# A change to a kernel

A Trainium2 kernel in raw Bass. Each change is traced through the code before it is run; then its result is given, and at the end why.

## The inputs

From the reference program:

~~~python
D_MODEL = 1024
BATCH = 1
SEQ = 512
DEPTH = 2
CHUNK = 64
N_MIXERS = 2
N_A = (DEPTH + 1) // 2
N_B = DEPTH // 2
D_RNN = D_MODEL
RG_BLOCKS = 4
RG_BW = D_RNN // RG_BLOCKS
CONV_W = 4
RG_C = 8.0
SB_HEADS = 16
SB_HEAD_DIM = D_MODEL // SB_HEADS
Q_BLOCK = 128
D_FF = int(math.ceil(8 * D_MODEL / 3 / 256) * 256)
RMS_EPS = 1e-6
GRID_W = 64
HEAD_DIM = 64
BLOCK = 128
A_HEADS = 8
A_KV = 2
B_HEADS = 8
B_KV = 2
WINDOW = 128
C_HEADS = 16
NA_ROWS = 8
NA_COLS = 16
MEM_LEN = 256
M_HEADS = 4
M_HEAD_DIM = 128
MEM_W = M_HEADS * M_HEAD_DIM
REL_BUCKETS = 32
REL_MAX_DIST = 128
ROPE_THETA = 10000.0
EPS = 1e-6
MIX_EVEN = A_HEADS * HEAD_DIM + B_HEADS * HEAD_DIM + MEM_W
MIX_ODD = C_HEADS * HEAD_DIM + MEM_W
SPLIT_EVEN = [A_HEADS * HEAD_DIM, A_KV * HEAD_DIM, A_KV * HEAD_DIM,
              B_HEADS * HEAD_DIM, B_KV * HEAD_DIM, B_KV * HEAD_DIM,
              MEM_W, MIX_EVEN]
IN_EVEN = sum(SPLIT_EVEN)
IN_ODD = sum(SPLIT_ODD)
N_EVEN = (DEPTH + 1) // 2
def setup_inputs(seed=0):
    out = dict(first_inputs(seed))
    for name, value in second_inputs(seed + 1).items():
        if name != "x":
            out[name + "_2"] = value
    return out
def setup_inputs(seed=0):
    import zlib
    import numpy as np
    out = dict(_drawn_inputs(seed))
    spreads = {}
    factors = {'norm_mix_g': 3.058,
     'norm_ffn_g': 2.798,
     'a_b_r': 8.0,
     'a_b_i': 8.0,
     'final_g': 2.829,
     'norm_gain_2': 5.211,
     'mem_norm_gain_2': 8.0,
     'q_norm_a_2': 8.0,
     'k_norm_a_2': 8.0,
     'sink_b_2': 8.0,
     'rel_bias_2': 3.503}
    for name, (base, spread) in spreads.items():
        noise = np.random.default_rng([zlib.crc32(name.encode()), seed]).standard_normal(out[name].shape)
        drawn = base * np.exp(spread * noise) if base else spread * noise
        out[name] = __import__('jax').numpy.asarray(drawn.astype(out[name].dtype))
    for name, factor in factors.items():
        out[name] = (out[name] * factor).astype(out[name].dtype)
    return out
~~~

## The kernel

This version passes the check below. Parts that the changes do not touch are left out, as marked.

~~~python
import math
from contextlib import ExitStack
import numpy as np
import concourse.bass as bass
from concourse import mybir
ACT = mybir.ActivationFunctionType
ALU = mybir.AluOpType
AX = mybir.AxisListType
F32 = mybir.dt.float32
F32R = mybir.dt.float32r
P = 128
S = 512
# ... lines 13 to 49 left out
def wait(eng, sem, value):
    if not isinstance(value, int) or value > 0:
        eng.wait_ge(sem, value)
STICK, GQA, WIN, MEMA, NBR = "stick", "gqa", "win", "mem", "nbr"
SEGS = [("stick", STICK, 8), ("gqa", GQA, 4), ("win", WIN, 4), ("mem0", MEMA, 2), ("nbr", NBR, 8), ("mem1", MEMA, 2)]
STEP0, OUT0, IN0, NRM0, NM0 = {}, {}, {}, {}, {}
_g = _o = _i = _r = _m = 0
for _s, _kind, _n in SEGS:
    STEP0[_s], OUT0[_s], IN0[_s], NRM0[_s], NM0[_s] = _g, _o, _i, _r, _m
    _m += 8 * _n * (_kind in (GQA, MEMA))
    _g += 8 * _n
    _o += _n * (2 if _kind == MEMA else 1)
    _i += 8 * _n * {STICK: 2, WIN: 0, NBR: 0}.get(_kind, 1)
    _r += 8 * _n * {STICK: 0, WIN: 2}.get(_kind, 1)
# ... lines 64 to 80 left out
EVEN_KIND.update({u: "mq" for u in (17, 19, 21)})
def key_chunks(kind, b):
    if kind == STICK:
        return list(range(b + 1))
    if kind == GQA:
        return list(range(4))
    if kind == MEMA:
# ... lines 88 to 94 stand in the diff
def program(nc, a):
    with ExitStack() as ctx:
        def sb(name, shape, dt=F32):
            return ctx.enter_context(nc.sbuf_tensor(name, shape, dt))
        def sem(name):
            return ctx.enter_context(nc.semaphore(name))
        def dram(name, shape):
# ... lines 102 to 141 left out
        QT, KT, VT, Vn = part(0, 2, S), part(1024, 2, S), part(2048, 2, S), part(3072, 2, S)
        Pb = part(4096, 4, S)
        PT = part(6144, 2, 4 * S)
        KT2 = part(10240, 2, S)
# ... lines 146 to 156 left out
        band, relv = PT[0:8, 0, 2 * S:3 * S], PT[0:8, 0, 3 * S:4 * S]
        yt, xr, rf = acc, gx, rm
        ring = [QT[:, 0, :], QT[:, 1, :], sq[:, 0, :], sq[:, 1, :]]
        raw = [Pb[:, 0, :]] + ring
        head_col = part(12288, 5, 8)
        turned = [(ht[:, 0, :], Pb[:, 1, :]), (ht[:, 1, :], PT[:, 1, 0:S])] + 3 * [(ht[:, 0, :], ht[:, 1, :])]
        ps = [ctx.enter_context(nc.psum_tensor(f"ps{i}", [P, S], F32)) for i in range(2)]
# ... lines 164 to 169 stand in the diff
        w_hi, w_lo = sem("w_hi"), sem("w_lo")
        w_used = sem("w_used")
        taken = sem("taken")
        mem_in, v_in, k_in = [sem("mem_in0"), sem("mem_in1")], sem("v_in"), sem("k_in")
        x_in = [sem(f"x_in{m}") for m in range(KD)]
        c_in, rope_in, rel_in = sem("c_in"), sem("rope_in"), sem("rel_in")
        sq_ok, acc_ok = sem("sq_ok"), sem("acc_ok")
        ms_ok, std_ok, rc_ok, rs_ok, bc_ok = (sem(n) for n in ("ms_ok", "std_ok", "rc_ok", "rs_ok", "bc_ok"))
        sg_ok, sg2_ok, acc2_ok = sem("sg_ok"), sem("sg2_ok"), sem("acc2_ok")
        prod_ok = sem("prod_ok")
        hh_ok, h_ok, r_ok = sem("hh_ok"), sem("h_ok"), sem("r_ok")
        xr_ok, gfe_ok, th_ok = sem("xr_ok"), sem("gfe_ok"), sem("th_ok")
        s_gate, gs_ok, qs_ok = sem("s_gate"), sem("gs_ok"), sem("qs_ok")
        x_ok, xf_ok = sem("x_ok"), sem("xf_ok")
        s_silu, s_prod = sem("s_silu"), sem("s_prod")
        yh_ok, y_ok = sem("yh_ok"), sem("y_ok")
        lam_e, lam_ok, dv = sem("lam_e"), sem("lam_ok"), sem("dv")
        xe_ok, ge_ok, xc_ok, ri_mm = sem("xe_ok"), sem("ge_ok"), sem("xc_ok"), sem("ri_mm")
        ri_ok, at_ok, m2_ok, mult_ok = sem("ri_ok"), sem("at_ok"), sem("m2_ok"), sem("mult_ok")
        yr_ok, wri_in, a_ok, pad_ok = sem("yr_ok"), sem("wri_in"), sem("a_ok"), sem("pad_ok")
        t_s, t_nm, t_e, t_p, t_t, t_pt = (sem(n) for n in ("t_s", "t_nm", "t_e", "t_p", "t_t", "t_pt"))
        t_in, t_nr = sem("t_in"), sem("t_nr")
        t_av = sem("t_av")
        v_tp, v_ok = sem("v_tp"), sem("v_ok")
        sb_ok, yt_ok = sem("sb_ok"), sem("yt_ok")
        one_ok = sem("one_ok")
        qa_ms, qa_std, qa_rc, qa_rs, qa_bc, qa_qn, qa_sw, qa_t, q_ok, k_ok = (
            sem(n) for n in ("qa_ms", "qa_std", "qa_rc", "qa_rs", "qa_bc", "qa_qn", "qa_sw", "qa_t", "q_ok", "k_ok"))
        ka_own, kb_ok, rf_ok, ns_ok = sem("ka_own"), sem("kb_ok"), sem("rf_ok"), sem("ns_ok")
        rel_mm, rel_ok, rel_st = sem("rel_mm"), sem("rel_ok"), sem("rel_st")
        ew_in, en_in = [sem("ew_in0"), sem("ew_in1")], [sem("en_in0"), sem("en_in1")]
        em_ok = sem("em_ok")
        m_st = [sem(f"m_st{i}") for i in range(4)]
        m_in, fin = sem("m_in"), sem("fin")
# ... lines 204 to 207 left out
        def _(sp):
            def load(u, slot, src):
                wait(sp, w_lo, u - 1)
# ... lines 211 to 220 left out
            for name, kc, n in STREAM:
                u0, w, row = UNIT0[name], a[f"w{kc}"], row0.get(kc, 0)
# ... lines 223 to 237 left out
        def _(pool):
            for dst, src in ((ident[:, :], "ident"), (ones[:, :], "ones")):
                pool.dma_start(dst, a[src]).then_inc(c_in, 16)
            pool.wait_ge(mem_in[1], 16)
            for dst, src in ((consts[:, :, :], "consts"), (tri_free[:, :], "tri_free"), (nmask[:, :], "nmask")):
                pool.dma_start(dst, a[src]).then_inc(k_in, 16)
            pool.dma_start(scr[:, 9224:10248], a["wri"][0]).then_inc(wri_in, 16)
            def store_mem(i):
                layer, is_v, m = i // 8, (i // 4) % 2, i % 4
                if is_v:
                    pool.wait_ge(v_ok, i - 3 if i < 8 else i - 7)
                else:
                    pool.wait_ge(taken, i + 1)
                if is_v:
                    dst, src = d_memv[layer, :, :, m * P:(m + 1) * P], memO[:, i % 4, :].rearrange("p (c d) -> p c d", c=2)
                else:
                    dst, src = d_memk[layer, :, m, :], memO[:, i % 4, :]
                pool.dma_start(dst, src).then_inc(m_st[i % 4], 16)
# ... lines 256 to 325 left out
        def _(pe):
            def products(slot, bank, k, kc, rh, rl, n, first_k=0):
                hi, lo = Wh[:, slot, k * P:(k + 1) * P], Wl[:, slot, k * P:(k + 1) * P]
# ... lines 329 to 331 left out
            def unit(u, slot, bank, kc=KD, rh=Hh, rl=Hl, n=S, ready=None, after=None):
                pe.wait_ge(w_lo, u + 1)
                for k in range(kc):
                    if ready:
                        pe.wait_ge(ready[0], ready[1] + k + 1)
                    mm = products(slot, bank, k, kc, rh, rl, n)
                    if k == kc - 1:
                        mm.then_inc(w_used, 1)
# ... lines 340 to 348 left out
            def mean_square(name, n=S, later=False):
# ... lines 350 to 352 left out
                for c in range(n // P):
                    mm = pe.matmul(ps[6][:, c:c + 1], acc[:, c * P:(c + 1) * P], ones[:, 0:1], start=True, stop=True)
                mm.then_inc(ms_ok, 1)
                if not later:
                    spread(name, n)
            def spread(name, n=S, diag=rstd, bank=ps[6]):
                for c in range(n // P):
                    pe.wait_ge(rs_ok, ROOTS[name] + c + 1)
                    mm = pe.matmul(bank[:, c * P:(c + 1) * P], ones[:, :], diag[:, c * P:(c + 1) * P],
                                   start=True, stop=True)
                mm.then_inc(bc_ok, 1)
            def out_proj(name, kc, ybase):
                u0, x0, b0 = UNIT0[name], X0[name], OUT_BANK[name]
                if name in DOWNS:
                    wait(pe, x_ok, x0)
# ... lines 368 to 373 left out
            def begin(name, m, k0, k1):
                u, kc = UNIT0[name] + m, OUT_KC[name]
                if k0 == 0:
                    pe.wait_ge(w_lo, u + 1)
                for k in range(k0, k1):
                    pe.wait_ge(y_ok, OUT_Y[name] + k + 1)
                    mm = products(m, ps[m], k, kc, Yh, Yl, S)
                    if k == kc - 1:
                        mm.then_inc(w_used, 1)
            def ffn_in(name, chunks, p0, ready):
                u0 = UNIT0[name]
                def chunk(c, par):
                    wait(pe, s_prod, c + (p0 - 1))
# ... lines 387 to 390 left out
                else:
                    wait(pe, s_prod, p0 - 1)
                    first_units(u0, (ps[0], ps[2]), ready)
                chunk(1, 1)
                with pe.Fori(1, chunks // 2) as it:
                    for par in range(2):
                        chunk(2 * it + par, par)
            def transpose_v(vt, n, bank=ps[7]):
                for c in range(n):
                    mm = pe.transpose(bank[:, c * P:(c + 1) * P], vt[:, c * P:(c + 1) * P], ident[:, :])
# ... lines 401 to 422 stand in the diff
                for h in range(2):
                    for n in range(len(key_chunks(kind, block_of(kind, t)))):
                        mm = pe.transpose(tr[:, h, n * P:(n + 1) * P], Pb[:, 2 * (t % 2) + h, n * P:(n + 1) * P], ident[:, :])
                mm.then_inc(t_t, 2)
            def mem_scores(g, par, j, queries):
                wait(pe, t_e, g - 1)
                pe.matmul(sc[:, j % 2, 0:MEM], queries[:, (j % 4) * P:(j % 4 + 1) * P],
                          memKa[:, 2 * par + j // 4, :], start=True, stop=True).then_inc(t_s, 1)
            def mem_turn(g, j):
                pe.wait_ge(t_p, g + 1)
                wait(pe, t_pt, g - 1)
                for n in range(2):
                    mm = pe.transpose(tr[:, j % 2, n * P:(n + 1) * P], Pb[:, j % 4, n * P:(n + 1) * P], ident[:, :])
                mm.then_inc(t_t, 1)
            def values(g, par, h, o):
                pe.wait_ge(t_pt, g + 1)
                wait(pe, yt_ok, o)
                m = 2 * par + h
                for c in range(2):
                    mm = pe.matmul(ps[6][:, :], memVa[:, c, m * P:(m + 1) * P], PT[:, h, c * S:(c + 1) * S],
                                   start=(c == 0), stop=(c == 1), skip_group_check=True)
                mm.then_inc(t_av, 1)
            def values_pair(kind, g, par, o, grp, v_need):
                pe.wait_ge(t_pt, g + 1)
                pe.wait_ge(v_ok, v_need)
                wait(pe, yt_ok, o)
                for c in range(4):
                    q0, q1 = query_range(kind, c)
                    for h in range(2):
                        vb, off = {STICK: (par, h), NBR: (par, h), GQA: (0, grp), WIN: (1, grp)}[kind]
                        mm = pe.matmul(ps[6][64 * h:64 * h + 64, q0:q1],
                                       Vn[:, vb, c * P + 64 * off:c * P + 64 * off + 64], PT[:, h, c * S + q0:c * S + q1],
                                       start=(c == 0), stop=(c == 3), skip_group_check=True)
                        if c == 3:
                            mm.then_inc(t_av, 1)
            def pump(j, nu, u0, t0, slot0):
                for x in range(j * nu, (j + 1) * nu):
# ... lines 460 to 463 left out
                    mm = products((slot0 + q) % 2, ps[(slot0 + q) % 2], k, KD, Hh, Hl, S)
                    if k == 7:
                        mm.then_inc(w_used, 1)
# ... lines 467 to 476 left out
            for i in range(4, 12):
                pe.wait_ge(taken, i - 3)
                mem_unit(i, i % 4)
                if 5 <= i <= 8:
                    pe.wait_ge(taken, i)
                    wait(pe, v_ok, i - 5)
                    transpose_v(memV[(i - 1) % 2], 2)
            u0 = UNIT0["rg_in"]
            def gates(n):
# ... lines 486 to 488 left out
                if n == 0:
                    pe.wait_ge(v_ok, 4)
                for t in range(4):
                    for k in range(2):
                        mm = pe.matmul(ps[4 + t][:, :], wri[:, t // 2, k, (t % 2) * P:(t % 2 + 1) * P], xc[:, k, :],
                                       start=(k == 0), stop=(k == 1))
                    mm.then_inc(ri_mm, 1)
            for n in range(RB):
                for q in range(4):
                    if q < 2:
                        wait(pe, xe_ok, 2 * n + q - 1)
                    else:
                        wait(pe, gs_ok, 2 * n + q - 3)
# ... lines 502 to 510 left out
            def turn_mem(i):
                pe.wait_ge(taken, i + 1)
                pe.wait_ge(v_ok, max(4, i - 9))
# ... lines 514 to 537 left out
            def pairs8(seg, kind, name, nu, nv0):
                g0, o0, ub, tb = STEP0[seg], OUT0[seg], UNIT0[name], TAKEN0[name]
                pe.wait_ge(taken, tb)
                first_units(ub, ps, "mix1" if kind == STICK else "odd")
                plain_units(name, 2, 1)
                def pair(i, par, first, last):
                    n_pump = (0 if kind == STICK else 1) if last else nu
                    def pumped(j):
                        if n_pump:
                            pump(j, n_pump, nu * i + (ub + 3), nu * i + (tb + 3), (nu * par + 3) % 2)
                    for t in range(4):
# ... lines 549 to 561 stand in the diff
                        if not (first and t == 0):
                            turn(kind, g - 2, (t - 1) % 4)
                        pumped(2 * t + 1)
                pair(0, 0, True, False)
                with pe.Fori(0, 3) as it:
                    pair(2 * it + 1, 1, False, False)
                    pair(2 * it + 2, 0, False, False)
                pair(7, 1, False, True)
                g = g0 + 64
                if kind == STICK:
# ... lines 572 to 574 left out
                    values_pair(kind, g - 1, 1, o0 + 7, 0, nv0 + 8)
# ... lines 576 to 578 left out
                else:
                    end_pair(kind, g, o0 + 7, 0, nv0 + 8, name, 32)
            def end_pair(kind, g, o, grp, v_need, name, first_q):
# ... lines 582 to 584 left out
                for k in range(8):
                    mm = products(u % 2, ps[u % 2], k, KD, Hh, Hl, S)
                    if k == 5:
                        turn(kind, g - 2, 3)
                mm.then_inc(w_used, 1)
                values_pair(kind, g - 1, 1, o, grp, v_need)
# ... lines 591 to 631 left out
            def two_mean_squares():
                mean_square("final", later=True)
                pe.wait_ge(acc2_ok, KD)
                for c in range(4):
                    mm = pe.matmul(ps[7][:, c:c + 1], sg[:, c * P:(c + 1) * P], ones[:, 0:1], start=True, stop=True)
                mm.then_inc(ms_ok, 1)
            ub, tb = UNIT0["even_in"], TAKEN0["even_in"]
            pe.wait_ge(k_in, 48)
            def head_mean(r):
                pe.wait_ge(qs_ok, r + 1)
                for c in range(4):
                    mm = pe.matmul(ps[7][:, 8 * r + 2 * c:8 * r + 2 * c + 2], Pb[:, 2 + r % 2, c * P:(c + 1) * P],
                                   blk_mean[:, 0:P:DH], start=True, stop=True)
                mm.then_inc(qa_ms, 1)
            def head_spread(r, diag=rstd, bank=ps[7]):
                pe.wait_ge(qa_rs, r + 1)
                for c in range(4):
                    mm = pe.matmul(bank[:, c * P:(c + 1) * P], diag[:, c * P:(c + 1) * P], ident[:, :],
                                   start=True, stop=True)
                mm.then_inc(qa_bc, 1)
# ... lines 652 to 668 left out
            def turn_v():
                pe.wait_ge(rel_ok, 1)
                transpose_v(VT[:, 0, :], 4, ps[5])
# ... lines 672 to 679 left out
            pe.wait_ge(v_ok, 17)
            pe.wait_ge(k_ok, 1)
            pe.wait_ge(qa_std, 2)
            for i in range(8):
                kind = GQA if i < 4 else WIN
                first = 7 + 2 * i
                for t in range(4):
                    g = STEP0["gqa"] + 8 * i + 2 * t
                    if t == 0 and i < 4:
                        pe.wait_ge(q_ok, i + 1)
                    if t == 0 and i >= 4:
# ... lines 691 to 697 stand in the diff
                    if i < 3 and t == 1:
# ... lines 699 to 706 stand in the diff
                        turn(kind if t else (GQA if i <= 4 else WIN), g - 2, (t - 1) % 4)
                    pump(2 * t + 1, 2, ub + first, tb + first, first % 2)
            g = STEP0["mem0"]
            end_pair(WIN, g, OUT0["gqa"] + 7, 1, 18, "even_in", 23)
            mem_heads("mem0", "even_in", 20, "even_out")
            out_proj("even_out", MIXC, Y0["even"])
# ... lines 713 to 717 left out
        def _(act):
            def split(u, slot, kc):
# ... lines 720 to 722 left out
                wait(act, w_used, u - 1)
                act.activation(Wh[:, slot, 0:kc * P], Wr[:, slot, 0:kc * P], ACT.Copy).then_inc(w_hi, 1)
            def square(norm, m, src, n=S):
                wait(act, acc_ok, SQUARES[norm] + m - 1)
                act.activation(sq[:, m % 2, 0:n], src, ACT.Square).then_inc(sq_ok, 1)
            def root(norm, n=S):
                act.wait_ge(ms_ok, NORMS[norm] + 1)
                act.activation(root_col[:, 0, 0:n // P], ps[6][:, 0:n // P], ACT.Sqrt, bias=v_col("eps"),
                               scale=1.0 / D).then_inc(std_ok, 1)
            def row_scale(norm, dst=rt, bank=ps[6], n=S):
                act.wait_ge(bc_ok, NORMS[norm] + 1)
                act.activation(dst[:, 0:n], bank[:, 0:n], ACT.Copy).then_inc(r_ok, 1)
            def chunk_hi(dst, src, gain):
                act.activation(dst, src, ACT.Copy, scale=gain).then_inc(hh_ok, 1)
            def out_proj(name, norm):
                u0, x0 = UNIT0[name], X0[name]
                for m in range(KD):
# ... lines 740 to 742 left out
                    if norm:
# ... lines 744 to 750 left out
                        if norm == "final":
                            wait(act, acc2_ok, m - 1)
# ... lines 753 to 772 left out
                ffn_in(f"gu{layer}a", FFA, p0, y0, True)
                out_proj(f"down{layer}a", None)
                ffn_in(f"gu{layer}b", FFB, p0 + FFA, y0 + FFA)
                out_proj(f"down{layer}b", norm)
            def exps(kind, g, t, i=0):
                w = P * len(key_chunks(kind, block_of(kind, t)))
                if kind == STICK:
# ... lines 780 to 786 stand in the diff
                for h in range(2):
                    j, x = 2 * t + h, 2 * (t % 2) + h
                    if kind == GQA:
                        act.wait_ge(t_nm, NM0["gqa"] + (g - STEP0["gqa"]) + 2)
                        wait(act, t_t, g - 2)
                        act.activation(Pb[:, x, 0:w], sc[:, h, 0:w], ACT.Exp, bias=stat[:, 1, j:j + 1], scale=DH ** -0.5,
                                       accum_out=stat[:, 2, j:j + 1]).then_inc(t_e, 1)
                        continue
                    act.wait_ge(sb_ok, g + ((32 if kind == NBR else 0) - STEP0[kind] + h + 1))
                    if kind == WIN:
                        act.activation(stat[:, 4, j:j + 1], v_col("sink", 2 * i + h), ACT.Exp, bias=stat[:, 1, j:j + 1])
                    act.activation(Pb[:, x, 0:w], Pb[:, x, 0:w], ACT.Exp, bias=stat[:, 1, j:j + 1], scale=-1.0,
                                   accum_out=stat[:, 2, j:j + 1]).then_inc(t_e, 1)
            def copy_t(kind, g, t):
                b = block_of(kind, t)
                cs = key_chunks(kind, b)
                n = len(cs)
                act.wait_ge(t_t, g + 2)
                act.activation(PT.rearrange("p h (c q) -> p h c q", c=4)[:, :, cs[0]:cs[0] + n, b * P:(b + 1) * P],
                               tr[:, :, 0:n * P].rearrange("p h (c q) -> p h c q", c=n), ACT.Copy).then_inc(t_pt, 2)
            def mem_exps(seg, g, j):
                act.wait_ge(t_nm, NM0[seg] + (g - STEP0[seg]) + 1)
                wait(act, t_t, g - 3)
                act.activation(Pb[:, j % 4, 0:MEM], sc[:, j % 2, 0:MEM], ACT.Exp, bias=stat[:, 1, j:j + 1],
# ... lines 811 to 816 left out
            def y_hi(o, chunk):
                act.wait_ge(yt_ok, o + 1)
                act.activation(Yh[:, chunk, :], yt[:, :], ACT.Copy).then_inc(yh_ok, 1)
            def copy_v(nv, par, bank=ps[7]):
                act.wait_ge(v_tp, nv)
                act.activation(Vn[:, par, :], bank[:, :], ACT.Copy).then_inc(v_ok, 1)
# ... lines 823 to 837 left out
            def store_v(i):
                act.wait_ge(v_tp, (i - 3) if i < 8 else (i - 7))
                wait(act, m_st[i % 4], 16 * (i // 4))
                act.activation(memO[:, i % 4, :], ps[7 if i < 12 else 6 + i % 2][:, 0:MEM], ACT.Copy)                    .then_inc(v_ok, 1)
# ... lines 842 to 869 left out
            for n in range(RB):
# ... lines 871 to 881 left out
                for t in range(4):
                    act.wait_ge(ri_mm, 4 * n + t + 1)
                    act.activation((gr, gi)[t // 2][:, t % 2, :], ps[4 + t][:, :], ACT.Sigmoid,
                                   bias=v_col(("b_r", "b_i")[t // 2], 2 * n + t % 2)).then_inc(ri_ok, 1)
# ... lines 886 to 902 left out
            def take(tag, t, o=0):
                if tag == "gate":
                    act.wait_ge(taken, t)
                    wait(act, yt_ok, o)
                    act.activation(sg[:, :], gx[:, :], ACT.Tanh).then_inc(th_ok, 1)
            def square_head(r):
                act.wait_ge(taken, TAKEN0["even_in"] + (1, 2, 4, 5, 6)[r])
                wait(act, qa_ms, r - 1)
                act.activation(Pb[:, 2 + r % 2, :], raw[r], ACT.Square).then_inc(qs_ok, 1)
            def pairs8(seg, kind, name, nu, nv0, tags, y0):
                g0, o0, ub, tb = STEP0[seg], OUT0[seg], UNIT0[name], TAKEN0[name]
                norm = "mix1" if kind == STICK else "odd"
# ... lines 915 to 920 left out
                def pair(i, par, first, last):
                    n_pump = (0 if kind == STICK else 1) if last else nu
                    def pumped(j):
                        if last and kind == STICK and j == 0:
                            split(ub + 25, 1, KD)
                        for q in range(n_pump):
# ... lines 927 to 929 left out
                            if (8 * q + 7) // n_pump == j:
                                take("gate" if last else tags[q], nu * i + (tb + 3 + q + 1), i + o0)
                    for t in range(4):
                        g = 8 * i + (g0 + 2 * t)
                        exps(kind, g, t)
                        pumped(2 * t)
                        if t == 1:
                            wait(act, t_av, 2 * i + g0 // 4)
# ... lines 938 to 944 stand in the diff
                pair(0, 0, True, False)
                with act.Fori(0, 3) as it:
                    pair(2 * it + 1, 1, False, False)
                    pair(2 * it + 2, 0, False, False)
                pair(7, 1, False, True)
                copy_t(kind, g0 + 62, 3)
            def mem_heads(seg, name, first_q, y0):
                g0, o0 = STEP0[seg], OUT0[seg]
# ... lines 953 to 957 left out
                for i in range(2):
                    for j in range(8):
# ... lines 960 to 966 left out
                        if j in (3, 7) and g - 4 >= g0:
                            hd = 2 * i + (j - 7) // 4
                            y_hi(o0 + hd, 8 + hd)
                        for q in range(2):
# ... lines 971 to 973 left out
                            if 4 * q + 3 == j:
                                take("gate", TAKEN0[name] + first_q + 4 + 2 * i + q + 1, o0 + 2 * i + q)
# ... lines 976 to 989 left out
            def head_roots(r0, r1):
                act.wait_ge(qa_ms, r1)
                act.activation(head_col[:, r0:r1, :], ps[7][:, 8 * r0:8 * r1].rearrange("p (r c) -> p r c", c=8), ACT.Sqrt,
                               bias=v_col("eps")).then_inc(qa_std, 1)
# ... lines 994 to 1008 left out
            copy_v(17, 0, ps[5])
            act.wait_ge(ka_own, 1)
            other_half(KT, 0)
            other_half(KT, 1).then_inc(k_ok, 1)
# ... lines 1013 to 1017 left out
            for i in range(8):
                kind = GQA if i < 4 else WIN
                first = 7 + 2 * i
                o = OUT0["gqa"] + i
                def pumped(j):
                    for q in range(2):
                        u = first + q
# ... lines 1025 to 1028 left out
                for t in range(4):
                    g = STEP0["gqa"] + 8 * i + 2 * t
                    exps(kind, g, t, i - 4)
                    pumped(2 * t)
                    if i == 0 and t == 1:
                        act.wait_ge(rel_st, 16)
                    if t == 1:
                        wait(act, t_av, STEP0["gqa"] // 4 + 2 * i)
# ... lines 1037 to 1043 stand in the diff
                        act.wait_ge(taken, tb + 7)
                        other_half(KT2, 0)
                        other_half(KT2, 1).then_inc(kb_ok, 1)
                    pumped(2 * t + 1)
            copy_t(WIN, STEP0["mem0"] - 2, 3)
            split(ub + 24, 0, KD)
            y_hi(OUT0["mem0"] - 1, 7)
# ... lines 1051 to 1054 left out
            y_hi(OUT0["mem1"] - 1, 7)
# ... lines 1056 to 1059 left out
        def _(dve):
# ... lines 1061 to 1066 left out
            def add_square(norm, m, n=S):
# ... lines 1068 to 1071 left out
                else:
                    dve.wait_ge(acc_ok, base)
                    dve.tensor_tensor(acc[:, 0:n], acc[:, 0:n], sq[:, m % 2, 0:n], ALU.add).then_inc(acc_ok, 1)
            def add_scaled(m):
# ... lines 1076 to 1078 left out
                else:
                    dve.wait_ge(acc2_ok, m)
                    dve.tensor_tensor(sg[:, :], sg[:, :], ht[:, m % 2, :], ALU.add).then_inc(acc2_ok, 1)
# ... lines 1082 to 1088 left out
            def chunk_lo(dst, src, gain, hi, count):
                dve.wait_ge(hh_ok, count)
                dve.scalar_tensor_tensor(dst, src, gain, hi.bitcast(F32), ALU.mult, ALU.subtract).then_inc(h_ok, 1)
# ... lines 1092 to 1125 left out
            def ffn_in(name, chunks, p0, y0, begun=False):
                u0 = UNIT0[name]
                def body(c, par, kc0, kc1):
# ... lines 1129 to 1133 left out
                    wait(dve, y_ok, c + (y0 - 2))
# ... lines 1135 to 1153 left out
            def before_exp(kind, g, t, i=0, par=0):
                b = block_of(kind, t)
                w = P * len(key_chunks(kind, b))
                if kind == STICK:
# ... lines 1158 to 1160 left out
                    dve.tensor_tensor(both[:, :, w - P:w], both[:, :, w - P:w],
                                      below.unsqueeze(1).to_broadcast([P, 2, P]), ALU.mult).then_inc(t_in, 2)
                    wait(dve, t_p, g)
                    for h in range(2):
                        hw = slice(h * w, h * w + w)
                        dve.tensor_tensor_scan(gs[:, hw][:, ::-1], keep[t % 2][:, hw][:, ::-1], tri_free[:, S - w:S][:, ::-1],
                                               1.0, ALU.mult, ALU.max).then_inc(t_in, 1)
                    wait(dve, t_t, g - 2)
                    dve.wait_ge(t_in, inner + 4)
                    x = 2 * (t % 2)
                    dve.tensor_tensor(Pb[:, x:x + 2, 0:w], both,
                                      gs[:, 1:2 * w + 1].rearrange("p (h w) -> p h w", h=2), ALU.mult).then_inc(t_p, 2)
                    return
                dve.wait_ge(t_s, g + 2)
                if kind == GQA:
                    inner = IN0["gqa"] + (g - STEP0["gqa"])
                    two = slice(2 * t, 2 * t + 2)
                    dve.tensor_reduce(stat[:, 0, two], sc[:, :, 0:w], AX.X, ALU.max).then_inc(t_in, 2)
                    dve.wait_ge(t_in, inner + 2)
                    dve.tensor_scalar(stat[:, 1, two], stat[:, 0, two], -DH ** -0.5, None, ALU.mult).then_inc(t_nm, 2)
                    return
                wait(dve, t_t, g - 2)
                for h in range(2):
                    j, x = 2 * t + h, 2 * (t % 2) + h
                    if kind == WIN:
                        off = {0: P}.get(b, 0)
                        bias, least = Ew[:, 2 * (i % 2) + h, off:off + w], nsink[:, 2 * i + h:2 * i + h + 1]
# ... lines 1188 to 1194 stand in the diff
                    return
                w = P * len(key_chunks(kind, block_of(kind, t)))
                n_in = 2 if kind == WIN else 1
                inner = NRM0[kind] + (g - STEP0[kind]) * n_in
                two = slice(2 * t, 2 * t + 2)
                dve.wait_ge(t_e, g + 2)
                if kind == WIN:
                    dve.tensor_tensor(stat[:, 2, two], stat[:, 2, two], stat[:, 4, two], ALU.add).then_inc(t_nr, 2)
                    dve.wait_ge(t_nr, inner + 2)
                dve.reciprocal(stat[:, 3, two], stat[:, 2, two]).then_inc(t_nr, 2)
                dve.wait_ge(t_nr, inner + 2 * n_in)
                for h in range(2):
                    j, x = 2 * t + h, 2 * (t % 2) + h
                    dve.tensor_scalar(Pb[:, x, 0:w], Pb[:, x, 0:w], stat[:, 3, j:j + 1], None, ALU.mult).then_inc(t_p, 1)
            def mem_before_exp(seg, g, j):
                inner = IN0[seg] + (g - STEP0[seg])
                dve.wait_ge(t_s, g + 1)
                dve.tensor_reduce(stat[:, 0, j:j + 1], sc[:, j % 2, 0:MEM], AX.X, ALU.max).then_inc(t_in, 1)
                dve.wait_ge(t_in, inner + 1)
                dve.tensor_scalar(stat[:, 1, j:j + 1], stat[:, 0, j:j + 1], -P ** -0.5, None, ALU.mult).then_inc(t_nm, 1)
            def mem_after_exp(seg, g, j):
                inner = NRM0[seg] + (g - STEP0[seg])
                dve.wait_ge(t_e, g + 1)
                dve.reciprocal(stat[:, 3, j:j + 1], stat[:, 2, j:j + 1]).then_inc(t_nr, 1)
                dve.wait_ge(t_nr, inner + 1)
                dve.tensor_scalar(Pb[:, j % 4, 0:MEM], Pb[:, j % 4, 0:MEM], stat[:, 3, j:j + 1], None, ALU.mult)\
                    .then_inc(t_p, 1)
            def mixed(kind, heads_done, gate_t, y_done):
                if gate_t is not None:
                    dve.wait_ge(th_ok, y_done + (1 - Y0["even"]))
                    dve.scalar_tensor_tensor(sg[:, :], sg[:, :], 1.0, gx[:, :], ALU.add, ALU.mult).then_inc(sg_ok, 1)
                    dve.wait_ge(sg_ok, y_done + (1 - Y0["even"]))
                dve.wait_ge(t_av, heads_done)
                wait(dve, y_ok, y_done)
                if kind == NBR:
                    dve.tensor_tensor(yt[:, :].rearrange("p (r g c) -> p r g c", r=GR, g=4),
                                      ps[6][:, :].rearrange("p (g r c) -> p r g c", g=4, r=GR)[:, ::-1, :, ::-1],
                                      sg[:, :].rearrange("p (r g c) -> p r g c", r=GR, g=4), ALU.mult).then_inc(yt_ok, 1)
                elif kind == WIN:
                    dve.tensor_tensor(yt[:, :].rearrange("p (b q) -> p b q", b=4),
                                      ps[6][:, :].rearrange("p (b q) -> p b q", b=4)[:, :, ::-1],
                                      sg[:, :].rearrange("p (b q) -> p b q", b=4), ALU.mult).then_inc(yt_ok, 1)
                elif kind == STICK:
                    dve.tensor_copy(yt[:, :], ps[6][:, :]).then_inc(yt_ok, 1)
                else:
                    dve.tensor_tensor(yt[:, :], ps[6][:, :], sg[:, :], ALU.mult).then_inc(yt_ok, 1)
# ... lines 1241 to 1257 left out
            def take_mem(i, bank):
                dve.wait_ge(w_used, (i if i < 12 else MEM_LAST + i - 12) + 1)
                if i % 8 < 4:
                    wait(dve, m_st[i % 4], 16 * (i // 4))
                    dst = memO[:, i % 4, :]
                else:
                    wait(dve, v_tp, i - 5 if i < 8 else i - 9)
                    dst = memV[i % 2]
# ... lines 1266 to 1304 left out
            def conv(n, q):
# ... lines 1306 to 1312 left out
                for tap in (2, 1, 0):
                    ins = dve.scalar_tensor_tensor(xc[:, q, :], xp[:, q, tap:tap + S], v_col("conv_w", 8 * tap + c),
# ... lines 1315 to 1370 left out
            def take(tag, u, slot, par=0, prior=0):
# ... lines 1372 to 1376 left out
                elif tag in ("q", "k", "v"):
                    dst = {"q": QT, "k": KT, "v": VT}[tag][:, par, :]
# ... lines 1379 to 1395 left out
                elif tag == "kb":
                    for grp in range(2):
                        rows = slice(64 * grp, 64 * grp + 64)
                        ins = dve.tensor_tensor(KT2[rows, grp, :], ps[slot][rows, :], rt[rows, :], ALU.mult)
# ... lines 1400 to 1402 left out
            def pairs8(seg, kind, name, nu, y0, tags):
                g0, o0, ub, tb = STEP0[seg], OUT0[seg], UNIT0[name], TAKEN0[name]
# ... lines 1405 to 1446 left out
            def mem_heads(seg, name, first_q, y0):
                g0, o0, ub = STEP0[seg], OUT0[seg], UNIT0[name]
# ... lines 1449 to 1523 left out
            def rotate_other(r, bank=ps[7]):
# ... lines 1525 to 1532 left out
                for grp in range(2):
                    rows = slice(64 * grp, 64 * grp + 64)
                    ins = dve.tensor_tensor(KT[rows, grp, :], cosine[rows, :], n[rows, :], ALU.add)
# ... lines 1536 to 1563 left out
            for i in range(8):
                kind = GQA if i < 4 else WIN
                first = 7 + 2 * i
# ... lines 1567 to 1611 left out
def tables():
# ... lines 1613 to 1636 left out
    for g, lo, hi in ((0, 16, 48), (1, 0, 48), (3, 0, 32)):
        cq = 16 * g + 15 - (np.arange(P) % 16)[:, None]
        ck = 16 * g + np.arange(lo, hi)[None, :] - 16
        cs = np.clip(cq - 8, 0, 48)
# ... lines 1641 to 1643 left out
def kernel(**inputs):
# ... lines 1645 to 1696 left out
    dram, ins = {}, {}
    for name, v in arrays.items():
        ins["in_" + name] = np.ascontiguousarray(v)
        dram[name] = nc.dram_tensor("in_" + name, ins["in_" + name].shape, F32, kind="ExternalInput").ap()
    dram["out"] = nc.dram_tensor("out_t", (KD, P, S), F32, kind="ExternalOutput").ap()
# ... lines 1702 to 1704 left out
~~~

## The check

Each version is built for the chip and then run in the instruction-level simulator with its race detector on. The run must end, and the outputs must be finite and agree with the reference within bounds. A version can fail by a data race, a semaphore race, a deadlock, NaN or inf, wrong values, a read of memory that it has not written, or a refusal by the build. The simulator fills memory that was never written with NaN and refuses most reads of bytes that still belong to an earlier tile. The race detector takes semaphore waits and drains, with what follows from them, as order. Queue order serves between TensorE's matmuls and transposes, except in the row-tile case below; on another engine it does not order a compute instruction's write after an earlier compute instruction's read, whatever the distance. It also counts as data races, when nothing orders them, two engines on one PSUM bank and 32-partition quadrant, reads included; two matmuls from different row tiles of one tiling mode into one bank and quadrant; and two Pool instructions in which different Q7 cores both read or both write the same 16 partitions, the cores being counted from each operand's start partition. A wait on an engine's compute instruction covers its earlier compute instructions. Most reads of SBUF or PSUM bytes last written under another tensor's name are refused, padding included.

## Change 1, to the kernel above

~~~diff
--- before.py
+++ after.py
@@ -88,7 +88,7 @@
         return [0, 1]
     return [c for c in (b - 1, b, b + 1) if 0 <= c < 4]
 def block_of(kind, t):
-    return 3 - t if kind == STICK else t
+    return {STICK: (3, 1, 2, 0), GQA: (0, 1, 2, 3)}.get(kind, (1, 0, 2, 3))[t]
 def query_range(kind, c):
     blocks = [b for b in range(4) if c in key_chunks(kind, b)]
     return blocks[0] * P, (blocks[-1] + 1) * P
@@ -164,6 +164,11 @@
         sc, tr = (ctx.enter_context(nc.psum_tensor(n, [P, 2, S], F32)) for n in ("sc", "tr"))
         ps += [sc[:, 0, :], sc[:, 1, :], tr[:, 0, :], tr[:, 1, :]]
         ps += [ctx.enter_context(nc.psum_tensor(f"ps{i}", [P, S], F32)) for i in range(6, 8)]
+        def pair_bank(kind, t):
+            w = P * len(key_chunks(kind, block_of(kind, t)))
+            if kind != GQA and t % 2:
+                return ps[7][:, 0:2 * w].rearrange("p (h w) -> p h w", h=2)
+            return sc[:, :, 0:w]
         d_memk, d_memv = dram("d_memk", (2, P, 4, MEM)), dram("d_memv", (2, P, 2, S))
         d_rel = dram("d_rel", (8, S))
         w_in = [sem("w_in0"), sem("w_in1")]
@@ -401,22 +406,30 @@
                 mm.then_inc(v_tp, 1)
             def scores(kind, g, par, t, grp=0, first=False, queries=None):
                 queries = QT[:, par, :] if queries is None else queries
-                b = block_of(kind, t)
                 if kind in (WIN, NBR) and not first:
                     pe.wait_ge(sb_ok, g + ((32 if kind == NBR else 0) - STEP0[kind]))
                 else:
                     wait(pe, t_e, g)
-                cs = key_chunks(kind, b)
-                k0, k1 = cs[0] * P, (cs[-1] + 1) * P
+                def head(t, h, c0, c1):
+                    b, lo, hi = block_of(kind, t), 64 * h, 64 * h + 64
+                    k0 = key_chunks(kind, b)[0] * P
+                    keys = {GQA: KT[lo:hi, grp, c0:c1], WIN: KT2[lo:hi, grp, c0:c1]}.get(kind, KT[lo:hi, par, c0:c1])
+                    return pe.matmul(pair_bank(kind, t)[:, h, c0 - k0:c1 - k0], queries[lo:hi, b * P:(b + 1) * P], keys,
+                                     start=True, stop=True)
+                def span(t):
+                    cs = key_chunks(kind, block_of(kind, t))
+                    return cs[0] * P, (cs[-1] + 1) * P
+                k0, k1 = span(t)
                 cuts = (k0, k0 + 256, k1) if k1 - k0 == S else (k0, k1)
+                if kind != GQA:
+                    head(t + 1, 0, *span(t + 1))
                 for c0, c1 in zip(cuts, cuts[1:]):
-                    for h in range(2):
-                        lo, hi = 64 * h, 64 * h + 64
-                        keys = {GQA: KT[lo:hi, grp, c0:c1], WIN: KT2[lo:hi, grp, c0:c1]}.get(kind, KT[lo:hi, par, c0:c1])
-                        mm = pe.matmul(sc[:, h, c0 - k0:c1 - k0], queries[lo:hi, b * P:(b + 1) * P], keys,
-                                       start=True, stop=True)
+                    for h in (0, 1) if kind == GQA else (1, 0):
+                        mm = head(t, h, c0, c1)
                         if c1 == k1:
                             mm.then_inc(t_s, 1)
+                if kind != GQA:
+                    head(t + 1, 1, *span(t + 1)).then_inc(t_s, 2)
             def turn(kind, g, t):
                 pe.wait_ge(t_p, g + 2)
                 wait(pe, t_pt, g)
@@ -549,13 +562,17 @@
                         g = 8 * i + (g0 + 2 * t)
                         if t == 0:
                             pe.wait_ge(taken, nu * i + (tb + 2))
-                        scores(kind, g, par, t, first=first and t == 0)
+                        if t % 2 == 0:
+                            scores(kind, g, par, t, first=first and t == 0)
                         pumped(2 * t)
                         if t == 0:
                             pe.wait_ge(taken, nu * i + (tb + 3))
                             wait(pe, v_ok, i + nv0)
-                            transpose_v(VT[:, par, :], 4)
+                            if not first:
+                                wait(pe, yt_ok, i + (o0 - 1))
+                            transpose_v(VT[:, par, :], 4, ps[6])
                         if t == 1 and not first:
+                            pe.wait_ge(v_ok, i + (nv0 + 1))
                             values_pair(kind, g - 3, 1 - par, i + (o0 - 1), 0, i + nv0)
                         if last and kind == STICK and t:
                             begin("sb_out", 0, 2 * t - 2, 2 * t)
@@ -691,7 +708,8 @@
                         pe.wait_ge(taken, tb + 2 * i + 2)
                     if t == 0 and i == 4:
                         pe.wait_ge(kb_ok, 1)
-                    scores(kind, g, i % 2, t, (i % 4) // 2, first=i % 4 == 0 and t == 0, queries=ring[i % 4])
+                    if kind == GQA or t % 2 == 0:
+                        scores(kind, g, i % 2, t, (i % 4) // 2, first=i % 4 == 0 and t == 0, queries=ring[i % 4])
                     pump(2 * t, 2, ub + first, tb + first, first % 2)
                     if i < 3 and t == 0:
                         head_spread(i + 2)
@@ -699,8 +717,11 @@
                         swap_halves(i + 2)
                     if t == 0 and i == 4:
                         pe.wait_ge(taken, tb + 8)
-                        transpose_v(VT[:, 1, :], 4)
+                        wait(pe, yt_ok, OUT0["gqa"] + 3)
+                        transpose_v(VT[:, 1, :], 4, ps[6])
                     if t == 1 and i > 0:
+                        if i == 4:
+                            pe.wait_ge(v_ok, 18)
                         values_pair(GQA if i <= 4 else WIN, g - 3, (i - 1) % 2, OUT0["gqa"] + i - 1, ((i - 1) % 4) // 2,
                                     17 if i <= 4 else 18)
                     if i > 0 or t > 0:
@@ -780,7 +801,7 @@
                     act.wait_ge(t_s, g + 2)
                     wait(act, t_p, g - 2)
                     for dst, scale in ((beta, DH ** -0.5), (keep, -DH ** -0.5)):
-                        ins = act.activation(dst[t % 2][:, 0:2 * w].rearrange("p (h w) -> p h w", h=2), sc[:, :, 0:w],
+                        ins = act.activation(dst[t % 2][:, 0:2 * w].rearrange("p (h w) -> p h w", h=2), pair_bank(kind, t),
                                              ACT.Sigmoid, scale=scale)
                     ins.then_inc(t_e, 2)
                     return
@@ -938,7 +959,7 @@
                         if not (first and t == 0):
                             copy_t(kind, g - 2, (t - 1) % 4)
                         if t == 0:
-                            copy_v(i + (nv0 + 1), par)
+                            copy_v(i + (nv0 + 1), par, ps[6])
                         if t == 2 and not first:
                             y_hi(i + (o0 - 1), i - 1)
                         pumped(2 * t + 1)
@@ -1037,7 +1058,7 @@
                     if i > 0 or t > 0:
                         copy_t(kind if t else (GQA if i <= 4 else WIN), g - 2, (t - 1) % 4)
                     if i == 4 and t == 0:
-                        copy_v(18, 1)
+                        copy_v(18, 1, ps[6])
                     if t == 2 and i > 0:
                         y_hi(o - 1, i - 1)
                     if i == 0 and t == 1:
@@ -1188,7 +1209,7 @@
                     else:
                         off = (0, 32, 32, 80)[b]
                         bias, least = Em[par][h][:, 8 * off:8 * off + w], 3e38
-                    dve.tensor_tensor_reduce(Pb[:, x, 0:w], sc[:, h, 0:w], bias, -1.0, least, ALU.add, ALU.min,
+                    dve.tensor_tensor_reduce(Pb[:, x, 0:w], pair_bank(kind, t)[:, h, :], bias, -1.0, least, ALU.add, ALU.min,
                                              stat[:, 1, j:j + 1]).then_inc(sb_ok, 1)
             def after_exp(kind, g, t):
                 if kind == STICK:
~~~

### Trace

1. The hunks, in the diff's order:
   - `block_of`: STICK takes blocks 3,1,2,0. WIN and NBR take 1,0,2,3. GQA is unchanged.
   - `pair_bank`: for odd t of non-GQA kinds, both heads go in `ps[7]`. Otherwise they go in `sc`.
   - `scores`: one non-GQA call now issues steps t and t+1, with new `t_s` increments.
   - PE `pair`: `scores` runs for even t only. `transpose_v` goes to `ps[6]` behind `yt_ok`, with a new `v_ok` wait before `values_pair`.
   - PE GQA/WIN loop: the same for WIN, with `v_ok` 18 at i == 4.
   - ACT: the sigmoids read `pair_bank`, and `copy_v` reads `ps[6]`.
   - DVE: `tensor_tensor_reduce` reads `pair_bank`.

2. Do the widths fit a bank? `ps[7]` is [128, 512] fp32, which is 2 KiB.
   - STICK t=1: b=1, two chunks, w=256, 2w=512. At t=3, b=0, w=128, 2w=256.
   - WIN and NBR t=1: b=0, chunks 0,1, w=256, 2w=512. At t=3, b=3, chunks 2,3, 2w=512.
   - Even t gives w of 512 and 384 for STICK, and 384 and 384 for WIN/NBR, each within one `sc` bank.

   All fit. Both heads of an odd step share one bank, at columns 0:w and w:2w. ACT and DVE may read PSUM fp32, so the operands are legal.

3. Does the new block order break the STICK scan? `gs[:, 1:2*w+1]` reads one column past the 2w that the scans write. At t=1 it reads column 512 and at t=2 column 768. Both were written by the b=3 scans, which cover 0:1024. Column 1024 at b=3 is read as before the change. Scan reuse stands behind `wait(dve, t_p, g)`. `keep[1]` and `beta[1]` now need 512 columns where they needed 768. `keep[0]` needs 1024 and then 768. No buffer grows. The WIN offset `{0: P}.get(b, 0)` and the NBR offset `(0, 32, 32, 80)[b]` go by b, so they follow the new order. Each block reaches PT through `copy_t` at its own b.

4. Transposes in `ps[6]`. In pair i at t=0, the last values written there belong to pair i-2, and `mixed` reads them with `yt_ok`. The new wait is `yt_ok >= i + (o0-1)`, the same count the next `values_pair` uses through `wait(pe, yt_ok, o)`. With o0 as base, i=1 needs o0, i=4 needs o0+3 and i=7 needs o0+6, each one pair behind. Then `pe.wait_ge(v_ok, i + (nv0+1))` stands before `values_pair`, so `copy_v` has read `ps[6]` first. `copy_v` is at ACT t == 0, while ACT's `t_av` wait is at t == 1, so no cycle arises. At i=4, `OUT0["gqa"] + 3` and `v_ok` 18 follow the same pattern. For the first pair no `yt_ok` wait is added. The `taken` waits there follow drains that used the broadcast scale, though part of those lines is left out.

5. Reuse of `ps[7]` between steps. Even `scores` at g waits `t_e >= g` (STICK or first), or `sb_ok >= g` relative to its segment (WIN, NBR). The last reader of `ps[7]` is step g-2: ACT sigmoid for STICK, counted by `t_e`, or DVE reduce, counted by `sb_ok`. At g=8 in STICK the wait is 8, which covers t=3 of the first pair. No reader is left behind. V transposes no longer use this bank here.

6. The order inside one non-GQA `scores` call. Take WIN, t=0, and name the matmuls:
   - A: `head(t + 1, 0, ...)`: rows 0:64, into `ps[7]` columns 0:256.
   - B: `head(t, 1, ...)`: rows 64:128, into `sc[:, 1]`, `t_s` +1.
   - C: `head(t, 0, ...)`: rows 0:64, into `sc[:, 0]`, `t_s` +1.
   - D: `head(t + 1, 1, ...)`: rows 64:128, into `ps[7]` columns 256:512, `t_s` +2.

   The contraction rows come from `queries[lo:hi]` and `keys[lo:hi]`, with lo = 64*h, so h=0 and h=1 are different row tiles of the same 64-row mode. Each output spans all 128 partitions, hence all four quadrants.

7. Is anything ordering A before D? The old code gave the heads separate banks, `sc[:, h]`. Now A and D both write `ps[7]`. Between them stand only B and C, with no `wait_ge`. A and C share a row tile, as do B and D; neither pair links A to D. Columns 0:256 and 256:512 are disjoint, but the Trainium skill's PSUM page says two TensorE writes from different row tiles of one tiling mode into one bank × quadrant raise the collision even so, and leaves synchronisation to software. The tensor engine page reports matmuls starting and ending in program order, but also concurrent row tiles; start order does not keep two from overlapping. The checker's rule excludes queue order across row tiles of one tiling mode in one bank and quadrant. The interleave puts distance between A and D and supplies no semaphore.

8. Does it recur? In STICK t=0, four matmuls (two cuts by two heads) lie between A and D, again without a wait. At t=2 it is C-like and B-like only, with A at w=128 and D at w=128. NBR and later WIN pairs do the same. The first instance is the first STICK pair, t=0, on every schedule.

9. `t_s` counts. At g, the steps give g+1, g+2, then g+4. The consumer (ACT for STICK, DVE for WIN and NBR) waits g+2 at step t and g+4 at step t+1. If D could finish before C, the value would be g+3 with C outstanding, a second weakness across row tiles. With in-order matmul completion, as the skill states, this one closes; it ranks below the bank conflict. By totals, both consumers get enough increments, so no deadlock appears.

10. Weighing: shapes, block order, `ps[6]` reuse and counts close. The pair A and D in `ps[7]`, from different row tiles and on shared quadrants, has no ordering wait and is met in the first STICK pair. The expected failure is a data race of the PSUM bank kind. The remaining doubt is whether the detector accepts the intervening matmuls as order.

Verdict before the run: it fails with a data race (chance of passing: 17 in 100).

### Result

The version failed with a data race.

~~~text
PsumBankConflict: PSUM bank conflict (core 0): PE WRITE(ps7) and the earlier PE WRITE(ps7) both use PSUM bank 7, partitions 0-31, and nothing orders them: the earlier instruction is PE instruction #2693 and engine PE is only synchronized with PE instructions through #2668. PSUM collision: two Tensor Engine matmuls from different row tiles (stationary operands at SBUF partitions 0 and 64, tiling mode 64x128) write the same PSUM bank quadrant (partitions 0-127 and 0-127) without ordering. The PE array runs different row tiles of one tiling mode concurrently; on trn2 this is NRT error 1004 (PSUM_COLLISION) at 4 or more fp32 columns per matmul and silently wrong sums at 1-2 columns.
Prior Instruction I-2989 :  PE Matmult wait:S[taken]>=18 out=[dt.float32@ps7_set:[[512, 128], [1, 256]]] in=[dt.float32@scr_set+1024:[[12800, 64], [1, 256]], dt.float32@scr_set+128:[[12800, 64], [1, 128]]] start_tensor_calc=True stop_tensor_calc=True tile_size=(64, 128) tile_position=(0, 0) 
Current Instruction I-2994 :  PE Matmult out=[dt.float32@ps7_set+256:[[512, 128], [1, 256]]] in=[dt.float32@scr_set+820224:[[12800, 64], [1, 256]], dt.float32@scr_set+819328:[[12800, 64], [1, 128]]] start_tensor_calc=True stop_tensor_calc=True tile_size=(64, 128) tile_position=(64, 0)  update:S[t_s]+=2
~~~

## Trying a fix

Steps 6, 7 and 8 of the trace found it: I-2989 is A, `head(t + 1, 0, ...)` at tile_position (0, 0), and I-2994 is D, `head(t + 1, 1, ...)` at (64, 0), both in `ps7`. The repair must order D after A; a wait on the `t_s` counts of B and C does.

~~~diff
--- before.py
+++ after.py
@@ -430,4 +430,5 @@
                             mm.then_inc(t_s, 1)
                 if kind != GQA:
+                    pe.wait_ge(t_s, g + 2)
                     head(t + 1, 1, *span(t + 1)).then_inc(t_s, 2)
             def turn(kind, g, t):
~~~

B and C raise `t_s` to g + 2, and a wait on them covers the earlier A, so D is ordered in STICK, WIN and NBR alike. The increments waited for are already issued, so the wait cannot deadlock, and D's increment now follows the counted ones. The next call's A stands behind `t_e` or `sb_ok`. The remaining risk is a hidden fault in the new use of `ps[6]` or `ps[7]` near left-out lines. Chance of passing: 81 in 100.

The patched version passed the check.

The run confirms that the wait orders D after A in each call it met; the patched version was not run on a chip. The patch cures the fault. It asks for slightly more than the bank needs, since D also waits for C in `sc[:, 0]`, another row tile, so their possible overlap is given up. That same wait closes step 9's count. The `ps[6]` hunks passed together with the rest, not alone.

## Why change 1 failed

The deciding rule stands in the stated check and the Trainium skill's PSUM page: different row tiles of one tiling mode in one bank and quadrant need software ordering, even at disjoint columns. Before the change no such order was needed, because each head had its own bank, `sc[:, h, ...]`. The hazard is real on trn2. Whether this pair would overlap there with four matmuls between was not run.

The trace in hindsight. The forecast before the first run was right, by the real cause. Steps 6 and 7 decided it, and step 8 placed it in the first STICK call.

The result settles the doubt in step 10: intervening matmuls do not count as order across row tiles. Step 9's weakness in `t_s` is gone from the patched version, since D's increment of 2 now comes after both counted increments have arrived.

Step 4's first-pair claim about `taken` and earlier drains rested partly on left-out lines. Step 5's "No reader is left behind" also rests on them where the first WIN call follows other users of `ps[7]`.

To carry over. When a change packs the outputs of matmuls from different row tiles of one tiling mode into one PSUM bank and 32-partition quadrant, check that a semaphore wait or a drain orders the later one after the earlier. Disjoint columns, or other matmuls issued between, do not order different row tiles of one tiling mode on one bank and quadrant.
